# A change to a kernel

A Trainium2 kernel in Tile. Each change is traced through the code before it is run; then its result is given, and at the end why.

## The inputs

From the reference program:

~~~python
D_MODEL = 1024
BATCH = 1
SEQ = 2048
DEPTH = 2
N_A_LAYERS = DEPTH // 2
N_B_LAYERS = DEPTH - N_A_LAYERS
SSM_EXPAND = 2
D_INNER = SSM_EXPAND * D_MODEL
SSM_HEAD_DIM = 64
SSM_HEADS = D_INNER // SSM_HEAD_DIM
SSM_GROUPS = 4
SSM_STATE = 128
CONV_WIDTH = 4
CHUNK = 256
CONV_DIM = D_INNER + 2 * SSM_GROUPS * SSM_STATE
SSM_IN_DIM = D_INNER + CONV_DIM + SSM_HEADS
MLA_HEADS = 16
QK_NOPE = 64
QK_ROPE = 32
V_HEAD = 64
Q_LORA = 384
KV_LORA = 256
ROPE_BASE = 10000.0
Q_BLOCK = 128
MLA_IN_DIM = Q_LORA + MLA_HEADS * V_HEAD
EPS = 1e-6
kernel_name = "yoco_mamba2_mla_hybrid"
~~~

The reference program's inputs, by name, type and shape:

~~~text
x: float32 [1, 2048, 1024]
positions: int32 [1, 2048]
g_pre: float32 [2, 1024]
ssm_w_in: float32 [1, 1024, 5152]
ssm_conv_w: float32 [1, 4, 3072]
ssm_conv_b: float32 [1, 3072]
ssm_dt_bias: float32 [1, 32]
ssm_A_log: float32 [1, 32]
ssm_D: float32 [1, 32]
ssm_g_out: float32 [1, 2048]
ssm_w_out: float32 [1, 2048, 1024]
kv_g_in: float32 [1024]
kv_w_down: float32 [1024, 288]
kv_g_latent: float32 [256]
kv_w_up: float32 [256, 2048]
mla_w_in: float32 [1, 1024, 1408]
mla_g_q: float32 [1, 384]
mla_w_uq: float32 [1, 384, 1536]
mla_w_out: float32 [1, 1024, 1024]
g_final: float32 [1024]
~~~

## The kernel

This version passes the check below. Parts that the changes do not touch are left out, as marked.

~~~python
from contextlib import ExitStack, nullcontext
from itertools import zip_longest
import numpy as np
import concourse.bass as bass
import concourse.tile as tile
from concourse import mybir
from concourse._compat import with_exitstack
F32 = mybir.dt.float32
F32R = mybir.dt.float32r
BF16 = mybir.dt.bfloat16
F16 = mybir.dt.float16
I32 = mybir.dt.int32
AF = mybir.ActivationFunctionType
ALU = mybir.AluOpType
AX = mybir.AxisListType
PSUM = bass.MemoryType.PSUM
DRAM = bass.MemoryType.DRAM
P = 128
T = 2048
D = 1024
DI = 2048
G = 4
H = 32
NH = 16
EPS = 1e-6
TB = 512
NB = T // TB
KD = D // P
NEG = -1.0e30
WRAW = 5
WSP = 5
AHEAD = 10
UPS = (0, 1, 2, 3, 6, 4, 5)
SZ = 4
EV0 = ['big', 'Xp', 'big', 'Sp', 'wsp']
EV1 = ['big', 'yT', 'Xp', 'big', 'Sp']
HELD = 3
READY = 8
ROOM = 1700, 1300, 900
TURN = 3
MSCALE = 64.0
LIFT = 2.75
MAGIC = 12582912.0
XSCALE = 1024.0
CSCALE = 2048.0
TINY = 2.0 ** -100
TWO_PI = 6.283185307179586
PI_LO = 3.1415925
INV = [
# ... lines 50 to 54 left out
PACKED = (("ident", P), ("triu", P), ("mask", P), ("g0", KD), ("go", 16), ("cw", 96), ("cb", 24),
          ("g1", KD), ("gk", KD), ("gkl", 2), ("gqs", 3), ("inv", 1),
          ("dtb", H), ("ea", H), ("Dsk", H))
PACK = sum(n for _, n in PACKED)
C1, C2, C3 = 6.28125, 1.93500518798828125e-3, 3.01991598196e-7
class Net:
    def __init__(self, tc, a):
        self.tc, self.nc, self.a = tc, tc.nc, a
        self.n = 0
        self.late = ["y", "Xd", "st0", "st1", "y", "Xd", "st2", "st3"]
    def name(self, s):
        self.n += 1
        return f"{s}_{self.n}"
    def t(self, pool, tag, shape, dt=F32, bufs=None):
        return pool.tile(shape, dt, name=self.name(tag), tag=tag, bufs=bufs)
    def mm3(self, out, l_hi, l_lo, r_hi, r_lo, start, stop):
        mm = self.nc.tensor.matmul
        mm(out, l_hi, r_hi, start=start, stop=False)
        mm(out, l_hi, r_lo, start=False, stop=False)
        mm(out, l_lo, r_hi, start=False, stop=stop)
    def sweep(self, nk, banks, weights, product, evacuate):
# ... lines 76 to 79 left out
        for n, (k, i) in enumerate(order):
# ... lines 81 to 85 left out
            if n % ni == ni - 1:
                yield
    def split(self, hi, lo, src, scale=None):
        nc = self.nc
        if scale is None:
            nc.scalar.activation(hi, src, AF.Copy)
            nc.vector.tensor_tensor(lo, src, hi.bitcast(F32), ALU.subtract)
        else:
            nc.scalar.activation(hi, src, AF.Copy, scale=scale)
            nc.vector.scalar_tensor_tensor(lo, src, scale, hi.bitcast(F32), ALU.mult, ALU.subtract)
    def pair16(self, hi, lo, src, scale=1.0):
        self.nc.scalar.activation(hi, src, AF.Copy, scale=scale)
        self.nc.vector.scalar_tensor_tensor(lo, src, scale, hi, ALU.mult, ALU.subtract)
    def kept(self, d, k, made, last):
        if k not in made:
            with self.tc.high_priority(AHEAD):
                c = min(2, last - k)
                u = self.t(self.wp, "wsp", [P, c, 2, d.shape[3]], F16, bufs=WSP)
                self.nc.sync.dma_start(u, d[k:k + c].rearrange("k p s c -> p k s c"))
            for j in range(c):
                made[k + j] = u[:, j, 0], u[:, j, 1]
        return made[k]
    def kept_late(self, d):
        with self.tc.high_priority(AHEAD):
            tag = self.late[0]
            self.late = self.late[1:] + self.late[:1]
            u = self.t(self.sp, tag, [P, 2, TB], F16, bufs=1 if tag[:2] == "st" else 2)
            self.nc.sync.dma_start(u, d)
        return u[:, 0], u[:, 1]
    def powers(self, ss, n, up, down):
        v = self.nc.vector
        ps = self.t(self.pp, "tr", [P, TB], bufs=4)
# ... lines 118 to 128 left out
    def w_in(self, kind, g, k):
        w = self.a["ssm_w_in"][k * P:(k + 1) * P]
        if kind == 0:
            return w[:, DI + DI:DI + DI + 1024].rearrange("p (n q c) -> p n q c", n=2, q=G)[:, :, g, :]
        c0 = (2 - kind) * DI + g * 512
        return w[:, c0:c0 + 512]
# ... lines 135 to 138 left out
        def fetch(kind, i, per):
            x, n = place(kind), D // per
            for j in range(per):
                d = x[:, j * n:(j + 1) * n]
                nc.sync.dma_start(d.rearrange("p (n c) -> p n c", n=2) if kind == 0 else d,
                                  self.w_in(kind, g, per * i + j))
                if hold:
                    self.held[kind, g, per * i + j] = d
            return x
# ... lines 148 to 159 left out
        lo, hi = kinds[0], kinds[-1] + 1
# ... lines 161 to 167 left out
    def settle(self):
        for d, u in self.owed:
            self.nc.sync.dma_start(d, u)
        self.owed = []
# ... lines 172 to 213 left out
    def rows_rms(self, tiles, junk, width):
        nc = self.nc
        ms = self.t(self.sm, "ms", [P, 4])
        for i, (x, j) in enumerate(zip(tiles, junk)):
            nc.scalar.activation(j, x, AF.Square, scale=float(width) ** -0.5,
                                 accum_out=ms[:, i:i + 1])
        return self.rsqrt(self.sm, ms[:, :len(tiles)], len(tiles))
    def transposed(self, tiles, k, tag="tr"):
        ps = self.t(self.pp, tag, [P, TB], bufs=4)
        for i, x in enumerate(tiles):
            self.nc.tensor.transpose(ps[:, i * P:(i + 1) * P], x[:, k * P:(k + 1) * P], self.ident)
        return ps
    def constants(self, cp):
        nc, a = self.nc, self.a
        self.pack = cp.tile([P, PACK], F32, name="pack")
        self.idb = cp.tile([P, P], BF16, name="idb")
        self.mk = cp.tile([P, P], BF16, name="mk")
        at = 0
        for name, n in PACKED:
            setattr(self, name, self.pack[:, at:at + n])
            at += n
    def layer_constants(self, cp):
# ... lines 236 to 240 left out
        self.ones_r = cp.tile([P, P], F32R, name="ones")
        self.ones = self.ones_r.bitcast(F32)
        nc.vector.memset(self.ones, 1.0)
        self.halo = cp.tile([P, 24, 3], F32, name="halo")
        nc.vector.memset(self.halo, 0.0)
        self.halfpi = cp.tile([P, 1], F32, name="halfpi")
        nc.vector.memset(self.halfpi, TWO_PI / 4)
        self.wdt = cp.tile([P, KD, 2, H], F16, name="wdt")
        self.up, self.down = (cp.tile([P, G, 3], F32, name=n) for n in ("up", "down"))
        gu = self.t(self.sm, "hs", [P, 53], bufs=1)
        self.gu = gu[:, 0:6 * KD].rearrange("p (g n k) -> p g n k", g=2, n=3)
        self.half = cp.tile([P, G], F32, name="half")
        self.xdown = cp.tile([P, 1], F32, name="xdown")
        self.gou, self.wod = (cp.tile([P, n], F32, name=m) for m, n in (("gou", 16), ("wod", G)))
        self.ku = cp.tile([P, 1], F32, name="ku")
        self.gains = cp.tile([P, 2 * KD + 2 + 3 + 2], F32, name="gains")
# ... lines 257 to 260 left out
        self.mdown = cp.tile([P, 5], F32, name="mdown")
        self.kdown, self.qdown, self.ddown, self.gdown, self.ghalf = (self.mdown[:, i:i + 1] for i in range(5))
        self.dtdown = cp.tile([P, 1], F32, name="dtdown")
# ... lines 264 to 281 left out
    def layers(self):
        with ExitStack() as ctx:
            tc = self.tc
            early = ExitStack()
            self.hh = early.enter_context(tc.tile_pool(name="hh", bufs=8, side="right"))
            self.wp = ctx.enter_context(tc.tile_pool(name="wp", bufs=4))
            self.sp = ctx.enter_context(tc.tile_pool(name="sp", bufs=2))
            cp = ctx.enter_context(tc.tile_pool(name="fc", bufs=1))
            self.fd = ctx.enter_context(tc.tile_pool(name="fd", bufs=2, space=DRAM))
            self.mamba(cp)
            self.mla(early)
    def mamba(self, cp):
# ... lines 294 to 303 left out
        def later(kind):
            return self.t(self.hh, "hx", [P, D], bufs=4)
        def together(*parts):
            for group in zip_longest(*parts):
                yield
        def beneath(part, *others):
            for _ in part:
                for other in others:
                    next(other, None)
                yield
        def behind(part, n):
            for _ in range(n):
                yield
            yield from part
# ... lines 318 to 324 left out
        def thinned(part, n):
            for m, _ in enumerate(part):
                yield
                if m % n == n - 1:
                    yield
        background = thinned(self.second_weights(), 2)
        for n, (b, g) in enumerate(items):
# ... lines 332 to 341 left out
            if n + 1 < len(items):
# ... lines 343 to 349 left out
                parts += [beneath(self.xbc(*items[n + 1]), beside, fresh),
                          beneath(self.zgate(*items[n + 1]), beside, turned)]
                if b < 2 or (b, g) == (NB - 1, G - 2):
                    parts.append(beside)
                total += 24
# ... lines 355 to 357 left out
            if g == G - 2:
                parts.append(turned)
                total += 2
                if b + 1 < NB:
                    parts.append(self.steps(b + 1))
                    total += 1
            scan, done, step = self.ssd(b, g), 0, 0
            for part in parts:
                for _ in part:
                    step += 1
                    while done * total < 20 * step and done < 20:
                        next(scan, None)
                        done += 1
            for _ in scan:
                pass
        self.tail = self.outp(*items[-1])
    def second_weights(self):
# ... lines 375 to 377 left out
        def make(todo):
            raws = []
            for m, (src, gain, d) in enumerate(todo):
# ... lines 381 to 384 left out
                if owed:
                    self.nc.sync.dma_start(*owed.pop())
                n = src.shape[1]
                u = self.t(self.wp, "wraw", [P, 2, n], F16, bufs=WRAW)
                self.pair16(u[:, 0], u[:, 1], raws[m][:, :n], gain)
                owed.append((d, u))
                yield
        def rows(w, k, c0, n):
            return w[k * P:(k + 1) * P, c0:c0 + n]
        w_in = a["mla_w_in"]
        todo = [(rows(w_in, k, 384, TB), self.g1u[:, k:k + 1], self.wg_d[0][k]) for k in range(KD)]
        todo += [(rows(a["kv_w_down"], k, 0, 288), self.gku[:, k:k + 1], self.wd_d[k]) for k in range(KD)]
        todo += [(rows(w_in, k, 0, 384), self.g1u[:, k:k + 1], self.wq_d[k]) for k in range(KD)]
        todo += [(rows(a["kv_w_up"], k, n * TB, TB), self.gklu[:, k:k + 1], self.wu_d[n][k])
                 for n in range(2) for k in range(2)]
        yield from make(todo)
        yield from self.value_weights(owed)
        todo = [(rows(a["mla_w_uq"], k, n * TB, TB), self.gqu[:, k:k + 1], self.wu_d[4 + n][k])
                for n in (2, 0, 1) for k in range(3)]
        todo += [(rows(w_in, k, 384 + TB, TB), self.g1u[:, k:k + 1], self.wg_d[1][k]) for k in range(KD)]
        yield from make(todo)
        self.nc.sync.dma_start(*owed.pop())
        yield
    def value_weights(self, owed):
        nc, v = self.nc, self.nc.vector
        for n in range(2):
            cs = slice(1024 + n * 512, 1536 + n * 512)
            raw = [self.t(self.wp, "wraw", [P, TB], bufs=WRAW) for _ in range(2)]
            for k in range(2):
                nc.sync.dma_start(raw[k], self.a["kv_w_up"][k * P:(k + 1) * P, cs])
            if owed:
                nc.sync.dma_start(*owed.pop())
            yield
            u = [self.t(self.wp, "wraw", [P, TB], F32R, bufs=WRAW) for _ in range(2)]
            for k in range(2):
                nc.scalar.activation(u[k], raw[k], AF.Abs, scale=self.gkl[:, k:k + 1])
            yield
            ps = self.t(self.pp, "tr", [P, TB], bufs=4)
            for k in range(2):
                nc.tensor.matmul(ps, self.ones_r, u[k], start=k == 0, stop=k == 1)
            x = self.t(self.sp, "cacc", [P, TB], bufs=2)
            v.tensor_scalar(x, ps, TINY, None, ALU.max)
            e = self.t(self.sp, "craw", [P, TB], I32, bufs=3)
            v.tensor_scalar(e, x.bitcast(I32), 23, None, ALU.logical_shift_right)
            f = self.t(self.sp, "cacc", [P, TB], I32, bufs=2)
            v.tensor_scalar(f, e, -1, 264, ALU.mult, ALU.add)
            v.tensor_scalar(f, f, 23, None, ALU.logical_shift_left)
            v.tensor_scalar(e[0:1], e[0:1], -25, None, ALU.add)
            v.tensor_scalar(e[0:1], e[0:1], 23, None, ALU.logical_shift_left)
            v.tensor_scalar(e[0:1].bitcast(F32), e[0:1].bitcast(F32), self.gdown[0:1], None, ALU.mult)
            nc.sync.dma_start(self.us_d[n * 512:(n + 1) * 512], e[0:1, :].bitcast(F32))
            for k in range(2):
                nc.gpsimd.tensor_tensor(raw[k], raw[k], f.bitcast(F32), ALU.mult)
            yield
            for k in range(2):
                w = self.t(self.wp, "wraw", [P, 2, TB], F16, bufs=WRAW)
                self.pair16(w[:, 0], w[:, 1], raw[k], self.gklv[:, k:k + 1])
                owed.append((self.wu_d[2 + n][k], w))
                yield
                nc.sync.dma_start(*owed.pop())
    def second_powers(self):
        nc, v, a = self.nc, self.nc.vector, self.a
        ss, first = self.t(self.sm, "hs", [P, 53], bufs=1), (0, 4, 13, 21, 45)
        def rows(w, k, c0, n):
            return w[k * P:(k + 1) * P, c0:c0 + n]
        pieces = [(rows(a["kv_w_up"], k, c * TB, TB), self.gkl[:, k:k + 1], ((0, 0, TB),))
                  for k in range(2) for c in range(2)]
        pieces += [(rows(a["mla_w_uq"], k, c * TB, TB), self.gqs[:, k:k + 1], ((1, 0, TB),))
                   for k in range(3) for c in range(3)]
        pieces += [(rows(a["kv_w_down"], k, 0, 288), self.gk[:, k:k + 1], ((2, 0, 256), (4, 256, 288)))
                   for k in range(KD)]
        pieces += [(rows(a["mla_w_in"], k, c0, n), self.g1[:, k:k + 1], ((3, 0, n),))
                   for k in range(KD) for c0, n in ((0, 384), (384, TB), (896, TB))]
        at, raws = list(first), []
        for m, (src, gain, sums) in enumerate(pieces):
            while len(raws) < min(m + 3, len(pieces)):
                raws.append(self.t(self.wp, "wraw", [P, TB], bufs=WRAW))
                ahead = pieces[len(raws) - 1][0]
                nc.sync.dma_start(raws[-1][:, :ahead.shape[1]], ahead)
            for i, lo, hi in sums:
                nc.scalar.activation(self.t(self.sp, "yt", [P, D], BF16, bufs=2)[:, lo:hi], raws[m][:, lo:hi],
                                     AF.Square, scale=gain, accum_out=ss[:, at[i]:at[i] + 1])
                at[i] += 1
# ... lines 468 to 479 left out
        ps = self.t(self.pp, "tr", [P, TB], bufs=4)
        nc.tensor.matmul(ps[:, 0:2], self.ones, x, start=True, stop=True)
        e = self.t(self.sm, "he", [P, 3], I32, bufs=1)
        v.tensor_copy(x, ps[:, 0:2])
        v.tensor_scalar(e[:, 0:2], x.bitcast(I32), 23, None, ALU.logical_shift_right)
        v.tensor_tensor(e[:, 2:3], e[:, 1:2], e[:, 0:1], ALU.subtract)
        v.tensor_scalar(e[:, 2:3], e[:, 2:3], 508, None, ALU.add)
        v.tensor_scalar(e[:, 2:3], e[:, 2:3], 2, None, ALU.logical_shift_right)
# ... lines 488 to 500 left out
    def load_x(self, b, src):
# ... lines 502 to 506 left out
        for c in range(4):
            for i, x in enumerate(xs):
                v = x[:, c * D // 4:(c + 1) * D // 4]
                if i == 3:
                    nc.scalar.activation(v, v, AF.Copy, scale=r[:, i:i + 1])
                else:
                    nc.vector.tensor_scalar(v, v, r[:, i:i + 1], None, ALU.mult)
    def prep(self, b):
        xs = self.xn.pop(b)
        self.xT[b] = []
        for k in range(KD):
            ps = self.transposed(xs, k)
            u = self.t(self.xq, "xT", [P, 2, TB], F16, bufs=8)
            self.pair16(u[:, 0, :], u[:, 1, :], ps, XSCALE)
            self.xT[b].append(u)
            if k % 4 == 3:
                yield
# ... lines 524 to 539 left out
    def fill(self, b):
        self.xT[b] = []
        for k in range(KD):
            u = self.t(self.xq, "xT", [P, 2, TB], F16, bufs=8)
            self.nc.sync.dma_start_transpose(u, self.xp_d[b][:, k * 2 * P:(k + 1) * 2 * P])
            self.xT[b].append(u)
            yield
    def xbc(self, b, g):
        nc, xT = self.nc, self.xT[b]
        outs = []
        for kind, chans, tag, bufs in ((0, [16 + g, 20 + g], "BC", 4), (1, [4 * g + j for j in range(4)], "xs", 8)):
            banks, made = [self.t(self.pp, "mm", [P, TB], bufs=4) for _ in chans], {}
            def weights(k):
                return self.wpair(b, kind, g, k, made)
            def product(bank, k, i, w, start, stop):
                s = slice(i * P, (i + 1) * P)
                self.mm3(bank, w[0][:, s], w[1][:, s], xT[k][:, 0, :], xT[k][:, 1, :], start, stop)
            def evacuate(bank, i):
                ch = chans[i]
                raw = self.t(self.sp, "craw", [P, TB + 3], bufs=3)
# ... lines 560 to 573 left out
    def zgate(self, b, g):
        nc, xT = self.nc, self.xT[b]
        banks, out, made = [self.t(self.pp, "mm", [P, TB], bufs=4) for _ in range(4)], [], {}
        def weights(k):
            return self.wpair(b, 2, g, k, made)
        def product(bank, k, i, w, start, stop):
            s = slice(i * P, (i + 1) * P)
            self.mm3(bank, xT[k][:, 0, s], xT[k][:, 1, s], *w, start, stop)
        def evacuate(bank, i):
            sz = self.t(self.sp, "sz", [P, TB], bufs=SZ)
            nc.scalar.activation(sz, bank, AF.Tanh, scale=self.half[:, g:g + 1])
            nc.vector.scalar_tensor_tensor(sz, sz, 1.0, bank, ALU.add, ALU.mult)
            out.append(sz)
        yield from self.sweep(KD, banks, weights, product, evacuate)
        self.sz[b, g] = out
    def rows_out(self, g, n, j):
        r0 = g * 512 + j * P
        return self.a["ssm_w_out"][r0:r0 + P, n * TB:(n + 1) * TB]
# ... lines 592 to 634 left out
    def outp(self, b, g):
# ... lines 636 to 641 left out
        for n in range(2):
            banks = [self.t(self.pp, "mm", [P, TB], bufs=4) for _ in range(4)]
            made = {}
            def weights(j):
                return self.w_out(b, g, n, j, made)
            def product(bank, j, i, w, start, stop):
                self.mm3(bank, yT[i][:, 0, j, :], yT[i][:, 1, j, :], *w, start, stop)
            def evacuate(bank, i):
                hv = hs[i][:, n * 512:(n + 1) * 512]
                nc.vector.scalar_tensor_tensor(hv, bank, rr[:, i:i + 1], hv, ALU.mult, ALU.add)
# ... lines 652 to 655 left out
    def steps(self, b):
        nc, v, xT = self.nc, self.nc.vector, self.xT[b]
        ps = self.t(self.pp, "tr", [P, TB], bufs=4)
# ... lines 659 to 665 left out
        ps = self.t(self.pp, "tr", [P, TB], bufs=4)
# ... lines 667 to 671 left out
        def tmp(tag):
            return self.t(self.sp, tag, [P, P])
        def b4(x):
            return x.unsqueeze(1).to_broadcast([P, 4, H])
        def v4(x):
            return x.rearrange("p (c h) -> p c h", c=4)
# ... lines 678 to 693 left out
        ps = self.t(self.pp, "tr", [P, TB], bufs=4)
# ... lines 695 to 705 left out
        d = self.fd.tile([P, P], F32, name=self.name("cumT"), tag="cumT")
# ... lines 707 to 709 left out
    def ssd(self, b, g):
# ... lines 711 to 716 left out
        def v8(x):
            return x.rearrange("p (h d) -> p h d", h=8)
        def pair(tag, n, bufs):
            return self.t(self.sp, tag, [P, 2, n], F32R, bufs=bufs)
        def halves(u, x):
            act(u[:, 0], x, AF.Copy)
            nc.gpsimd.tensor_tensor(u[:, 1], x, u[:, 0].bitcast(F32), ALU.subtract)
            return u
        def turn(y):
            ps = self.t(self.pp, "tr", [P, TB], bufs=4)
            for j in range(4):
                nc.tensor.transpose(ps[:, j * P:(j + 1) * P], y[:, j * P:(j + 1) * P], self.ident)
            u = self.t(self.sp, "yT", [P, 2, 4, P], F16 if b else F32R, bufs=4)
            (self.pair16 if b else self.split)(u[:, 0], u[:, 1], ps.rearrange("p (j t) -> p j t", j=4))
            self.yT[b, g].append(u)
# ... lines 732 to 734 left out
        for c in range(4):
            s = slice(c * P, (c + 1) * P)
            h0 = c * H + g * 8
            def heads(x):
                return x[:, h0:h0 + 8].unsqueeze(2).to_broadcast([P, 8, 64])
            first = b == 0 and c == 0
            last = b == NB - 1 and c == 3
            def between():
                pi = self.t(self.pp, "tr", [P, TB], bufs=4)
                self.mm3(pi, Ct[:, 0], Ct[:, 1], old[:, 0], old[:, 1], True, True)
                t = self.t(self.sp, "yt", [P, TB], bufs=2)
                v.tensor_tensor(v8(t), v8(pi), heads(ecum), ALU.mult)
                return t
            E = self.t(self.sp, "big", [P, D], bufs=2).rearrange("p (h t) -> p h t", h=8)
# ... lines 749 to 757 left out
            CB = self.t(self.sp, "CB", [P, P], bufs=2)
# ... lines 759 to 833 left out
    def ev(self, dt=F32R):
        self.evs = self.evs[1:] + self.evs[:1]
        tag = self.evs[0]
        if tag == "wsp":
            return self.t(self.wp, tag, [P, 2, TB], dt, bufs=WSP)
        bufs = {"big": 2, "yT": 4}.get(tag, 1)
        return self.t(self.sp, tag, [P, 2, TB], dt, bufs=bufs)
    def mla(self, early):
        def go(part, n=99):
            for _ in range(n):
                if next(part, self) is self:
                    break
# ... lines 846 to 907 left out
    def rope(self, p1, p2, cos, sin, d1, d2, n, t0, scale=1.0):
        nc, v = self.nc, self.nc.vector
        for pa, fa, pb, fb, op, d in ((p1, cos, p2, sin, ALU.subtract, d1), (p1, sin, p2, cos, ALU.add, d2)):
            x = self.t(self.sp, "cacc", [P, TB], bufs=2)
            y = self.t(self.sp, "craw", [P, TB], bufs=3)
            v.tensor_tensor(x[:n], pa[:n], fa[:n], ALU.mult)
            v.tensor_tensor(y[:n], pb[:n], fb[:n], ALU.mult)
            v.tensor_tensor(x[:n], x[:n], y[:n], op)
            u = self.ev(F16)
            self.pair16(u[:n, 0, :], u[:n, 1, :], x[:n], scale)
            nc.gpsimd.dma_start(d[:, :, t0:t0 + TB], u[:n])
    def token_gemm(self, xT, w, width, tag):
        banks = [self.t(self.pp, tag, [P, TB], bufs=4) for _ in range(4)]
        for k in range(KD):
            u = w(k)
            for i in range(4):
                s = slice(i * P, (i + 1) * P)
                self.mm3(banks[i][:, :width], xT[k][:, 0, s], xT[k][:, 1, s],
                         u[0][:, :width], u[1][:, :width], k == 0, k == KD - 1)
        return banks
    def latent(self, banks, width, total, down):
        nc = self.nc
        raw = [self.t(self.sp, "xs", [P, TB], bufs=8) for _ in range(4)]
        for i in range(4):
            nc.scalar.activation(raw[i][:, :total], banks[i][:, :total], AF.Copy, scale=down)
        nrm = [x[:, :width] for x in raw]
        r = self.rows_rms(nrm, [self.t(self.sp, "yt", [P, D], BF16, bufs=2)[:, :width] for _ in raw], width)
        for i in range(4):
            nc.vector.tensor_scalar(nrm[i], nrm[i], r[:, i:i + 1], None, ALU.mult)
        return nrm, raw
    def turned(self, nrm, scale, tag):
        out = []
        for k in range(nrm[0].shape[1] // P):
            ps = self.transposed(nrm, k)
            u = self.t(self.sp, tag, [P, 2, TB], F16, bufs=4)
            self.pair16(u[:, 0], u[:, 1], ps, scale)
            out.append((u[:, 0], u[:, 1]))
        return out
    def mla_kv_down(self, b, tables):
        nc, made = self.nc, {}
        banks = self.token_gemm(self.xT[NB + b], lambda k: self.kept(self.wd_d, k, made, KD), 288, "mm")
        nrm, raw = self.latent(banks, 256, 288, self.ddown)
        yield
        self.cT = self.turned(nrm, CSCALE, "BC")
        pk = []
        for j in range(2):
            ps = self.t(self.pp, "tr", [P, TB], bufs=4)
            for i in range(4):
                nc.tensor.transpose(ps[0:16, i * P:(i + 1) * P], raw[i][:, 256 + 16 * j:272 + 16 * j], self.ident)
            pk.append(ps)
        self.rope(pk[0], pk[1], *tables, self.kr_d[0:16], self.kr_d[16:32], 16, b * TB, self.ku[:16])
    def mla_cq(self, b):
        made = {}
        banks = self.token_gemm(self.xT[NB + b], lambda k: self.kept(self.wq_d, k, made, KD), 384, "tr")
        nrm, _ = self.latent(banks, 384, 384, self.gdown)
        yield
        self.qT += self.turned(nrm, XSCALE, "yT")
    def mla_gate(self, b, n):
        nc, v, xT, t0, made = self.nc, self.nc.vector, self.xT[NB + b], b * TB, {}
        banks = [self.t(self.pp, "mm" if n == 0 else "tr", [P, TB], bufs=4) for _ in range(4)]
        def weights(k):
            return self.kept_late(self.wg_d[n][k]) if b + n else self.kept(self.wg_d[n], k, made, KD)
        def product(bank, k, i, w, start, stop):
            s = slice(i * P, (i + 1) * P)
            self.mm3(bank, w[0][:, s], w[1][:, s], xT[k][:, 0, :], xT[k][:, 1, :], start, stop)
        def evacuate(bank, i):
            sz = self.t(self.sp, "xs", [P, TB], bufs=8)
            nc.scalar.activation(sz, bank, AF.Tanh, scale=self.ghalf)
            v.scalar_tensor_tensor(sz, sz, 1.0, bank, ALU.add, ALU.mult)
            r0 = n * 512 + i * P
            (nc.sync if b == NB - 1 else nc.gpsimd).dma_start(self.gate_d[r0:r0 + P, t0:t0 + TB], sz)
        yield from self.sweep(KD, banks, weights, product, evacuate)
    def mla_up(self, b, tables):
        nc, cT, t0 = self.nc, self.cT, b * TB
        def bank(tag):
            return self.t(self.pp, tag, [P, TB], bufs=4)
        def chan(xT, u, i, tag):
            ps, s = bank(tag), slice(i * P, (i + 1) * P)
            for k, x in enumerate(xT):
                self.mm3(ps, u[k][0][:, s], u[k][1][:, s], x[0], x[1], k == 0, k == len(xT) - 1)
            return ps
        def out(ps, d, scale):
            u = self.ev(F16)
            self.pair16(u[:, 0, :], u[:, 1, :], ps, scale)
            nc.gpsimd.dma_start(d[:, :, t0:t0 + TB], u)
        def groups():
            for n in UPS:
                made, nk = {}, 2 if n < 4 else 3
                yield n, [self.kept(self.wu_d[n], k, made, nk) for k in range(nk)]
        todo = groups()
        ahead = next(todo)
        while ahead:
            (n, w), ahead = ahead, next(todo, None)
            qT = self.qT
            for i in range(2 if n == 6 else 4):
                r0 = n % 2 * 512 + i * P
                if n < 2:
                    out(chan(cT, w, i, "tr"), self.kn_d[r0:r0 + P], self.kdown)
                elif n < 4:
                    ps, s = bank("tr"), slice(i * P, (i + 1) * P)
                    for k in range(2):
                        self.mm3(ps, cT[k][0][:, s], cT[k][1][:, s], *w[k], k == 0, k == 1)
                    u = self.ev(F16).rearrange("p a b -> p (a b)")
                    uv = u.rearrange("p (h s d) -> p h s d", h=8, s=2)
                    self.pair16(uv[:, :, 1, :], uv[:, :, 0, :], ps.rearrange("p (h d) -> p h d", h=8), 2.0 ** -15)
                    c0 = (n - 2) * 1024
                    nc.gpsimd.dma_start(self.v_d[t0 + i * P:t0 + (i + 1) * P, c0:c0 + 1024], u)
                elif n < 6:
                    out(chan(qT, w, i, "mm"), self.qn_d[r0:r0 + P], self.qdown)
                else:
                    self.rope(chan(qT, w, i, "mm"), chan(qT, w, i + 2, "mm"), *tables, self.q1_d[i * P:(i + 1) * P],
                              self.q2_d[i * P:(i + 1) * P], P, t0, self.qdown)
                yield
    def open_heads(self):
        nc = self.nc
        self.tail = ExitStack()
        self.hp = self.tail.enter_context(
            self.tc.tile_pool(name="hp", bufs=2, side="right", reuse_waits="tile"))
        kv = [self.t(self.hp, f"K{i}", [P, 4 * T], F16, bufs=1) for i in range(2)]
        self.keys = [u[0:98, 0:2 * T].rearrange("p (s t) -> p s t", s=2) for u in kv]
        self.vals = [u[:, 2 * T:2 * T + T // P * 130].rearrange("p (k d) -> p k d", d=130) for u in kv]
        self.quer = {}
        for i in range(2):
            at = 2 * T + T // P * 130
            Q = self.quer[0, i] = kv[i][0:98, at:at + 2 * TB].rearrange("p (s t) -> p s t", s=2)
            self.fill_q(Q, 0, i)
            nc.gpsimd.memset(self.keys[i][96:98, 0, :], MSCALE)
            nc.gpsimd.memset(self.vals[i][:, :, 128:130], 2.0 ** -14)
        self.load_k(0, 0, NB - 1)
    def load_vq(self):
        self.load_k(0, NB - 1, NB)
        self.load_v(0)
    def load_k(self, h, lo, hi):
        nc, ts, K = self.nc, slice(lo * TB, hi * TB), self.keys[h % 2]
        nc.sync.dma_start(K[0:64, :, ts], self.kn_d[h * 64:(h + 1) * 64, :, ts])
        nc.sync.dma_start(K[64:96, :, ts], self.kr_d[:, :, ts])
    def load_v(self, h):
        V = self.vals[h % 2]
        self.nc.sync.dma_start(V[:, :, 0:128], self.v_d[:, h * P:(h + 1) * P].rearrange("(k p) d -> p k d", p=P))
    def load_q(self, h, n):
        Q = self.quer[h, n] = self.t(self.xq, "xT", [98, 2, TB], F16, bufs=8)
        self.fill_q(Q, h, n)
    def fill_q(self, Q, h, n):
        nc, ts = self.nc, slice(n * TB, (n + 1) * TB)
        nc.sync.dma_start(Q[0:64], self.qn_d[h * 64:(h + 1) * 64, :, ts])
        nc.sync.dma_start(Q[64:80], self.q1_d[h * 16:(h + 1) * 16, :, ts])
        nc.sync.dma_start(Q[80:96], self.q2_d[h * 16:(h + 1) * 16, :, ts])
    def load_wo(self, k):
        raw = self.t(self.wo, "wr", [P, 2, TB], bufs=4)
        self.nc.sync.dma_start(raw.rearrange("p n c -> p (n c)"), self.a["mla_w_out"][k * P:(k + 1) * P, :])
        self.wraw.append(raw)
    def attention(self):
        with ExitStack() as ctx:
            self.wo = self.tail.enter_context(self.tc.tile_pool(name="wo", bufs=1, side="right", reuse_waits="tile"))
            self.wraw = []
            sp = ctx.enter_context(self.tc.tile_pool(name="asp", bufs=2, reuse_waits="tile"))
            self.ap = ctx.enter_context(self.tc.tile_pool(name="ap", bufs=2, space=PSUM, reuse_waits="tile"))
            with self.tc.manual_schedule(engines={mybir.EngineType.PE}):
                self.heads(sp)
    def cuts(self, qb, j):
        kv = qb * TB + (j + 1) * P
        return [(at, min(TB, kv - at)) for at in range(0, kv, TB)]
    def raise_fence(self, fence):
        self.nc.gpsimd.memset(fence[:, :TB], -LIFT)
        self.nc.gpsimd.tensor_scalar(fence[:, TB:], self.mk, -LIFT, None, ALU.add)
        return fence
    def peaks(self, s, Q, K, fence, junk, peak, i, j, last):
        w = K.shape[1]
        self.nc.tensor.matmul(s[:, :w], Q[0:96], K[0:96], start=True, stop=True)
        at = TB + P - w if last else 0
        self.nc.vector.tensor_tensor_reduce(
            junk[:, :w], s[:, :w], fence[:, at:at + w], -1.0 / MSCALE, peak[:, i - 1, j:j + 1] if i else 3.0e38,
            ALU.add, ALU.min, accum_out=peak[:, i, j:j + 1])
    def turn_peaks(self, n, e, u, r):
        nc = self.nc
        nc.scalar.activation(u[:, 0:4], e, AF.Copy)
        nc.gpsimd.tensor_tensor(u[:, 4:8], e, u[:, 0:4], ALU.subtract)
        nc.vector.transpose(r, u)
        nc.sync.dma_start(self.m_d[n], r)
    def rows(self, n, Q):
        rows = self.m_d[n].rearrange("(g r) q -> r g q", r=32)
        for k in range(2):
            self.nc.sync.dma_start(Q[96 + k:97 + k, 0, :].rearrange("p (j g q) -> p j g q", j=4, q=32),
                                   rows[4 * k:4 * k + 4].unsqueeze(0))
    def first_maxima(self):
        nc = self.nc
# ... lines 1094 to 1100 left out
        peak = misc[:, at + 192:at + 288].bitcast(F32).rearrange("p (n i j) -> p n i j", n=3, i=4)
        nc.gpsimd.memset(turned, 0.0)
        ts = slice(2 * TB, 3 * TB)
        nc.sync.dma_start(Q2[0:64], self.qn_d[0:64, 0, ts])
        nc.sync.dma_start(Q2[64:80], self.q1_d[0:16, 0, ts])
        nc.sync.dma_start(Q2[80:96], self.q2_d[0:16, 0, ts])
        K = self.keys[0]
        for n in range(3):
            Q = Q2 if n == 2 else self.quer[0, n][:, 0]
            for j in range(4):
                parts = self.cuts(n, j)
                for i, (c0, w) in enumerate(parts):
                    s = self.t(self.pp, "mm", [P, TB], bufs=4)
                    self.peaks(s, Q[:, j * P:(j + 1) * P], K[:, 0, c0:c0 + w], fence, junk, peak[:, n], i, j,
                               i == len(parts) - 1)
                    if j < 3 or i < len(parts) - 1:
                        yield
            self.turn_peaks(n, peak[:, n, n], turned[:, 32 * n:32 * n + 32], rT[:, 32 * n:32 * n + 32])
            if n < 2:
                self.rows(n, self.quer[0, n])
            yield
    def heads(self, sp):
        nc, v, act, mm = self.nc, self.nc.vector, self.nc.scalar.activation, self.nc.tensor.matmul
        keys, vals, quer = self.keys, self.vals, self.quer
        turned = [self.t(sp, f"nm{i}", [P, 32], F16, bufs=1) for i in range(3)]
        for u in turned:
# ... lines 1127 to 1133 left out
        for n, (h, qb) in enumerate(jobs):
            for j in range(4):
                parts = self.cuts(qb, j)
                for i, (c0, w) in enumerate(parts):
                    chunks.append((n, j, i, c0, w, i == len(parts) - 1))
                    cols.append(cols[-1] + w + 2 * P)
            ends.append(len(chunks))
        duos = [(n, kb) for n, (h, qb) in enumerate(jobs) for kb in range(0, 4 * qb + 4, 2)]
        due = [cols[ends[duos[min(i + (READY if i > 8 else 3), len(duos) - 1)][0]]] for i in range(len(duos))]
        for i in range(len(duos) - 2, -1, -1):
            n, kb = duos[i + 1]
            left = kb - 4 * jobs[n][1]
            due[i] = max(due[i], due[i + 1] - (ROOM[0] if left < 0 else ROOM[1 + left // 2]))
        peak, outs, pairs = {}, {}, {}
        def bank():
            return self.t(self.ap, "s", [P, TB], bufs=6)
        def maxima(n, j, i, c0, w, last):
            h, qb = jobs[n]
            if (j, i) == (0, 0):
                peak[n] = self.t(sp, "mx", [P, 4, 4], bufs=4)
                if n + 2 < len(jobs):
                    self.load_q(*jobs[n + 2])
            Q, K, qs = quer[h, qb], keys[h % 2], slice(j * P, (j + 1) * P)
            junk = self.t(sp, "junk", [P, TB], BF16, bufs=1)
            self.peaks(bank(), Q[:, 0, qs], K[:, 0, c0:c0 + w], fence, junk, peak[n], i, j, last)
            if last and j == 3:
                self.turn_peaks(n, peak.pop(n)[:, i], turned[n % 3], self.t(sp, "rT", [P, 32], F16, bufs=2))
                self.rows(n, quer[h, qb])
        def scores(n, kb):
            h, qb = jobs[n]
            Q, K = quer[h, qb], keys[h % 2]
            x = self.t(sp, "x", [P, 2 * TB], bufs=4)
# ... lines 1166 to 1168 left out
            for b in range(2):
                j = max(kb + b - 4 * qb, 0)
                ks, c = slice((kb + b) * P, (kb + b + 1) * P), slice(j * P, TB)
                s = bank()[:, c]
                mm(s, K[0:98, 0, ks], Q[0:98, 0, c], start=True, stop=False)
                mm(s, K[0:96, 0, ks], Q[0:96, 1, c], start=False, stop=False)
                mm(s, K[0:96, 1, ks], Q[0:96, 0, c], start=False, stop=kb < 4 * qb)
                if kb >= 4 * qb:
                    mm(s[:, 0:P], self.mk, self.idb, start=False, stop=True)
                o = x[:, TB:2 * TB - j * P] if b else x[:, c]
                act(o, s, AF.Exp)
                ends.append(j * P)
                if b == 0:
                    yield
            at, end = ends[0], 2 * TB - ends[1]
            act(u[:, 0, at:end], x[:, at:end], AF.Copy)
            if made == len(chunks):
                lows(u, x, at, TB, v)
                lows(u, x, TB, end, nc.gpsimd)
            elif kb < 4 * qb:
                lows(u, x, at, end, nc.gpsimd)
            else:
                fresh.append((u, x, at, end, v))
        def lows(u, x, at, end, engine):
            cut = [at, TB, end] if engine is nc.gpsimd and at < TB else [at, end]
            for a, b in zip(cut, cut[1:]):
                engine.tensor_tensor(u[:, 1, a:b], x[:, a:b], u[:, 0, a:b], ALU.subtract)
        def values(n, kb, u):
            h, qb = jobs[n]
            V = vals[h % 2]
            if kb == 0:
                outs[n] = self.t(self.ap, "o", [P, 4, P], bufs=2)
            for b in range(2):
                k = kb + b
                jj = max(k - 4 * qb, 0)
                for j in range(jj, 4):
                    o = outs[n][:, j]
                    at = TB + (j - jj) * P if b else j * P
                    hi, lo = u[:, 0, at:at + P], u[:, 1, at:at + P]
                    mm(o[:, 0:64], hi, V[:, k, 0:64], start=k == 0 and j == 0, stop=False, skip_group_check=True)
                    mm(o[:, 0:65], hi, V[:, k, 64:129], start=False, stop=False, skip_group_check=True)
                    mm(o[:, 0:65], lo, V[:, k, 64:129], start=False, stop=k == 4 * qb + j, skip_group_check=True)
                if b == 0:
                    yield
            if kb == 4 * qb + 2:
                finish(n)
            if kb == 4 * NB - 2 and h + 2 < NH:
                self.load_k(h + 2, 0, NB)
                self.load_v(h + 2)
        def finish(n):
            h, qb = jobs[n]
            O = outs.pop(n)
            ri = self.t(sp, "ri", [P, 4], bufs=2)
            v.reciprocal(ri, O[:, :, 64])
            if (h // 2, qb) not in pairs:
                pairs[h // 2, qb] = self.t(sp, "Op", [P, 4, 2, 64], bufs=6)
            v.tensor_tensor(pairs[h // 2, qb][:, :, h % 2, :], O[:, :, 0:64],
                            ri.unsqueeze(2).to_broadcast([P, 4, 64]), ALU.mult)
            if h % 2:
                later.append((step[0] + TURN, lambda: store(h, qb)))
        def store(h, qb):
            op = pairs.pop((h // 2, qb))
            ps = bank()
            for j in range(4):
                nc.tensor.transpose(ps[:, j * P:(j + 1) * P], op[:, j].rearrange("p h d -> p (h d)"), self.ident)
            o = self.t(sp, "Os", [P, TB], bufs=2)
            act(o, ps, AF.Copy)
            r0 = (h // 2) * P
            done = nc.sync.dma_start(self.o_d[r0:r0 + P, qb * TB:(qb + 1) * TB], o)
            if h == NH - 3:
                with self.tc.issue_after(done.ins):
                    self.load_wo(qb)
        step, later, held, fresh, made = [0], [], [], [], ends[2]
        self.load_k(1, 0, NB)
        self.load_v(1)
        def waiting():
            for at, f in list(later):
                if at <= step[0]:
                    later.remove((at, f))
                    f()
        def some(due):
            nonlocal made
            while cols[made] < due:
                maxima(*chunks[made])
                made += 1
        for i, (n, kb) in enumerate(duos):
            step[0] = i
            old, base = fresh[:], cols[made]
            fresh.clear()
            first = scores(n, kb)
            second = values(*held.pop(0)) if len(held) > HELD - 1 and i >= HELD else iter(())
            next(first, None)
            some(base + (due[i] - base) // 4)
            next(second, None)
            some(base + (due[i] - base) // 2)
            next(first, None)
            some(base + (due[i] - base) * 3 // 4)
            while old:
                lows(*old.pop(0))
            next(second, None)
            waiting()
            some(due[i])
        while fresh:
            lows(*fresh.pop(0))
        while held:
            step[0] += 1
            for _ in values(*held.pop(0)):
                pass
            waiting()
# ... lines 1278 to 1280 left out
    def back(self):
        nc, a, v, hp = self.nc, self.a, self.nc.vector, self.hp
        with ExitStack() as ctx:
            sp = ctx.enter_context(self.tc.tile_pool(name="bsp", bufs=2, reuse_waits="tile"))
            self.sp = sp
            us = self.t(self.sm, "us", [P, KD])
            nc.sync.dma_start(us, self.us_d.rearrange("(k p) -> p k", p=P))
            W = []
            def weights(k):
                if 2 <= k < 6:
                    W.append(self.t(self.wo, "W", [P, 2, 2, TB], F32R, bufs=4))
                elif k % 2 == 0:
                    pair = self.t(hp, f"K{k // 6}", [P, 2, 2, 2, TB], F32R, bufs=1)
                    W.extend((pair[:, 0], pair[:, 1]))
                hi, lo = W[k][:, :, 0], W[k][:, :, 1]
                nc.scalar.activation(hi, self.wraw[k], AF.Copy)
                v.tensor_tensor(lo, self.wraw[k], hi.bitcast(F32), ALU.subtract)
                if k + 4 < KD:
                    self.load_wo(k + 4)
            def gated(b, k):
                early = b == 0 and k < 2
                ts, rows = slice(b * TB, (b + 1) * TB), slice(k * P, (k + 1) * P)
                if early:
                    s = self.t(self.xq, "xT", [P, 2, TB], bufs=8)
                else:
                    s = self.t(sp, "os", [P, 2, TB], bufs=3)
                o, gt = s[:, 0], s[:, 1]
                nc.sync.dma_start(o, self.o_d[rows, ts])
                nc.sync.dma_start(gt, self.gate_d[rows, ts])
                v.scalar_tensor_tensor(o, o, us[:, k:k + 1], gt, ALU.mult, ALU.mult)
                u = self.t(self.xq, "xT", [P, 2, TB], F32R, bufs=8) if early else \
                    self.t(sp, "oT", [P, 2, TB], F32R, bufs=9)
                self.split(u[:, 0, :], u[:, 1, :], o)
                return u
            def bank(n):
                return self.t(self.pp, ("mm", "tr")[n], [P, TB], bufs=4)
            def products(ps, u, k, i, n):
                s = slice(i * P, (i + 1) * P)
                self.mm3(ps, u[:, 0, s], u[:, 1, s], W[k][:, n, 0], W[k][:, n, 1], k == 0, k == KD - 1)
            def residual(h, ps, n):
                hv = h[:, n * 512:(n + 1) * 512]
                v.tensor_tensor(hv, hv, ps, ALU.add)
            def final(b, tiles, at):
                r = self.rows_rms(tiles, [self.t(sp, "junk", [P, D], BF16, bufs=2) for _ in tiles], D)
                for i, h in enumerate(tiles):
                    r0 = b * TB + (at + i) * P
                    v.scalar_tensor_tensor(h, h, r[:, i:i + 1], gf, ALU.mult, ALU.mult)
                    nc.sync.dma_start(a["out"][r0:r0 + P, :], h)
            def rows(b):
                hs = [self.t(sp, "h", [P, D], bufs=5) for _ in range(4)]
                for i in range(4):
                    r0 = b * TB + i * P
                    nc.sync.dma_start(hs[i], self.h_d[r0:r0 + P, :])
                return hs
            banks = {(n, i): bank(n) for n in range(2) for i in range(4)}
            for k in range(KD):
                weights(k)
# ... lines 1338 to 1341 left out
                if k == 2:
                    gf = sp.tile([P, D], F32, name="gf")
                    nc.sync.dma_start(gf, a["g_final"].partition_broadcast(P))
            hs = rows(0)
            for b in range(1, NB):
                oT = []
                for n in range(2):
# ... lines 1349 to 1354 left out
                oT += [gated(b, k) for k in range(6, KD)]
                hs = rows(b)
                if b < NB - 1:
                    for n in range(2):
                        for i in range(4):
                            banks[n, i] = bank(n)
                        for k in range(KD):
                            for i in range(4):
                                products(banks[n, i], oT[k], k, i, n)
            for i, h in enumerate(hs):
                ms = self.t(sp, "ms", [P, 2], bufs=2)
                for n in range(2):
                    ps, hv = bank(n), h[:, n * 512:(n + 1) * 512]
                    for k in range(KD):
                        products(ps, oT[k], k, i, n)
                    residual(h, ps, n)
                    nc.scalar.activation(self.t(sp, "junk", [P, D], BF16, bufs=2)[:, :512], hv, AF.Square,
                                         scale=float(D) ** -0.5, accum_out=ms[:, n:n + 1])
                    if n == 0:
                        v.tensor_tensor(hv, hv, gf[:, :512], ALU.mult)
                v.tensor_tensor(ms[:, 0:1], ms[:, 0:1], ms[:, 1:2], ALU.add)
                r = self.rsqrt(self.sm, ms[:, 0:1], 1)
                lo, hi, r0 = h[:, :512], h[:, 512:], (NB - 1) * TB + i * P
                nc.scalar.activation(lo, lo, AF.Copy, scale=r)
                nc.sync.dma_start(a["out"][r0:r0 + P, :512], lo)
                v.scalar_tensor_tensor(hi, hi, r, gf[:, 512:], ALU.mult, ALU.mult)
                nc.sync.dma_start(a["out"][r0:r0 + P, 512:], hi)
    def run(self):
        tc = self.tc
        with ExitStack() as whole:
            cp = whole.enter_context(tc.tile_pool(name="const", bufs=1))
            dp = whole.enter_context(tc.tile_pool(name="dram", bufs=1, space=DRAM))
            banks = ExitStack()
            self.pp = banks.enter_context(tc.tile_pool(name="pp", bufs=4, space=PSUM, reuse_waits="tile"))
            self.sm = whole.enter_context(tc.tile_pool(name="sm", bufs=4))
            self.constants(cp)
            self.h_d = dp.tile([T, D], F32, name="h_d")
            self.gate_d = dp.tile([D, T], F32, name="gate_d")
            self.o_d = dp.tile([D, T], F32, name="o_d")
            self.xp_d = [dp.tile([TB, 2 * D], F16, name=f"xp{b}_d") for b in range(2 * NB)]
            self.m_d = dp.tile([NH * NB, P, 32], F16, name="m_d")
            self.qn_d = dp.tile([1024, 2, T], F16, name="qn_d")
            self.q1_d = dp.tile([256, 2, T], F16, name="q1_d")
            self.q2_d = dp.tile([256, 2, T], F16, name="q2_d")
            self.kn_d = dp.tile([1024, 2, T], F16, name="kn_d")
            self.kr_d = dp.tile([32, 2, T], F16, name="kr_d")
            self.v_d = dp.tile([T, 2048], F16, name="v_d")
            self.wd_d = dp.tile([KD, P, 2, 288], F16, name="wd_d")
            self.wq_d = dp.tile([KD, P, 2, 384], F16, name="wq_d")
            self.wg_d = [dp.tile([KD, P, 2, TB], F16, name=f"wg{n}_d") for n in range(2)]
            self.wu_d = [dp.tile([2 if n < 4 else 3, P, 2, TB], F16, name=f"wu{n}_d") for n in range(7)]
            self.us_d = dp.tile([1024], F32, name="us_d")
            self.wi_d = [dp.tile([G, KD // 2, P, 2, 2, n], F16, name=f"wi{i}_d") for i, n in enumerate((256, 512, 512))]
            self.wo_d = dp.tile([G, 2, 2, P, 2, 2, TB], F16, name="wo_d")
            self.xq = whole.enter_context(tc.tile_pool(name="xq", bufs=8, side="right"))
            self.layers()
            banks.close()
            self.attention()
            self.pp = banks.enter_context(tc.tile_pool(name="pe", bufs=4, space=PSUM, reuse_waits="tile"))
            self.back()
            banks.close()
            self.tail.close()
def layout(x, positions, g_pre, ssm_w_in, ssm_conv_w, ssm_conv_b, ssm_dt_bias, ssm_A_log, ssm_D,
           ssm_g_out, ssm_w_out, kv_g_in, kv_w_down, kv_g_latent, kv_w_up, mla_w_in, mla_g_q,
           mla_w_uq, mla_w_out, g_final):
    def cols(v):
        return np.asarray(v).reshape(-1, P).T
# ... lines 1422 to 1424 left out
    pack = {
        "ident": np.eye(P, dtype=np.float32),
        "triu": (i[:, None] <= i[None, :]).astype(np.float32),
        "mask": np.where(i[:, None] >= i[None, :], 0.0, NEG).astype(np.float32),
        "inv": np.tile(np.array(INV, np.float32), P // 16)[:, None],
# ... lines 1430 to 1432 left out
        "dtb": np.tile(np.asarray(ssm_dt_bias), (P, 1)), "ea": np.tile(np.asarray(ssm_A_log), (P, 1)),
        "Dsk": np.tile(np.asarray(ssm_D), (P, 1)),
# ... lines 1435 to 1447 left out
def kernel(**inputs):
# ... lines 1449 to 1453 left out
    for k, v in arrays.items():
        aps[k] = nc.dram_tensor(f"in_{k}_dram", v.shape, mybir.dt.from_np(v.dtype), kind="ExternalInput").ap()
    aps["out"] = nc.dram_tensor("out_0_dram", (T, D), F32, kind="ExternalOutput").ap()
# ... lines 1457 to 1461 left out
~~~

## The check

Each version is built for the chip and then run in the instruction-level simulator with its race detector on. The run must end, and the outputs must be finite and agree with the reference within bounds. A version can fail by a data race, a semaphore race, a deadlock, NaN or inf, wrong values, a read of memory that it has not written, or a refusal by the build. The simulator fills memory that was never written with NaN and refuses most reads of bytes that still belong to an earlier tile. Tile gives a tile its slot at its first write; tiles of one tag take their slots in the order in which the code first writes them, while other ready work may be reordered; a deadlock over slots is found when the kernel is built.

## Change 1, to the kernel above

~~~diff
--- before.py
+++ after.py
@@ -1221,20 +1221,18 @@
             ri = self.t(sp, "ri", [P, 4], bufs=2)
             v.reciprocal(ri, O[:, :, 64])
             if (h // 2, qb) not in pairs:
-                pairs[h // 2, qb] = self.t(sp, "Op", [P, 4, 2, 64], bufs=6)
-            v.tensor_tensor(pairs[h // 2, qb][:, :, h % 2, :], O[:, :, 0:64],
-                            ri.unsqueeze(2).to_broadcast([P, 4, 64]), ALU.mult)
+                pairs[h // 2, qb] = self.t(sp, "Op", [P, 4, 2, P], F16, bufs=6)
+            o = self.t(sp, "On", [P, 4, 64], bufs=3)
+            v.tensor_tensor(o, O[:, :, 0:64], ri.unsqueeze(2).to_broadcast([P, 4, 64]), ALU.mult)
+            hi, lo = (pairs[h // 2, qb][:, :, m, h % 2 * 64:(h % 2 + 1) * 64] for m in range(2))
+            act(hi, o, AF.Copy)
+            nc.gpsimd.tensor_tensor(lo, o, hi, ALU.subtract)
             if h % 2:
                 later.append((step[0] + TURN, lambda: store(h, qb)))
         def store(h, qb):
-            op = pairs.pop((h // 2, qb))
-            ps = bank()
-            for j in range(4):
-                nc.tensor.transpose(ps[:, j * P:(j + 1) * P], op[:, j].rearrange("p h d -> p (h d)"), self.ident)
-            o = self.t(sp, "Os", [P, TB], bufs=2)
-            act(o, ps, AF.Copy)
-            r0 = (h // 2) * P
-            done = nc.sync.dma_start(self.o_d[r0:r0 + P, qb * TB:(qb + 1) * TB], o)
+            op, c0 = pairs.pop((h // 2, qb)), (h // 2) * 2 * P
+            done = nc.sync.dma_start(self.o_d[qb][:, c0:c0 + 2 * P].rearrange("(j p) c -> p j c", p=P),
+                                     op.rearrange("p j m c -> p j (m c)"))
             if h == NH - 3:
                 with self.tc.issue_after(done.ins):
                     self.load_wo(qb)
@@ -1305,8 +1303,10 @@
                 else:
                     s = self.t(sp, "os", [P, 2, TB], bufs=3)
                 o, gt = s[:, 0], s[:, 1]
-                nc.sync.dma_start(o, self.o_d[rows, ts])
+                z = self.t(sp, "oz", [P, 2, TB], F16, bufs=3)
+                nc.sync.dma_start_transpose(z, self.o_d[b][:, 2 * k * P:2 * (k + 1) * P])
                 nc.sync.dma_start(gt, self.gate_d[rows, ts])
+                nc.gpsimd.tensor_tensor(o, z[:, 0], z[:, 1], ALU.add)
                 v.scalar_tensor_tensor(o, o, us[:, k:k + 1], gt, ALU.mult, ALU.mult)
                 u = self.t(self.xq, "xT", [P, 2, TB], F32R, bufs=8) if early else \
                     self.t(sp, "oT", [P, 2, TB], F32R, bufs=9)
@@ -1390,7 +1390,7 @@
             self.constants(cp)
             self.h_d = dp.tile([T, D], F32, name="h_d")
             self.gate_d = dp.tile([D, T], F32, name="gate_d")
-            self.o_d = dp.tile([D, T], F32, name="o_d")
+            self.o_d = [dp.tile([TB, 2 * D], F16, name=f"o{b}_d") for b in range(NB)]
             self.xp_d = [dp.tile([TB, 2 * D], F16, name=f"xp{b}_d") for b in range(2 * NB)]
             self.m_d = dp.tile([NH * NB, P, 32], F16, name="m_d")
             self.qn_d = dp.tile([1024, 2, T], F16, name="qn_d")
~~~

### Trace

1. The hunks, in order.
- `finish`: tag "Op" goes from [P,4,2,64] F32 to [P,4,2,P] F16, bufs=6. A new tag "On" is [P,4,64] F32, bufs=3. A ScalarE copy writes `hi` in F16, and a GpSimd subtract writes `lo`.
- `store`: the four PE transposes, one "s" bank and tag "Os" go. One DMA writes `self.o_d[qb][:, c0:c0+2P]`.
- `gated`: new tag "oz" is [P,2,TB] F16, bufs=3. A transposing DMA fills it, and a GpSimd add writes `o`.
- `run`: `o_d` becomes NB DRAM tiles of [TB, 2D] F16.

2. Space in attention. "Op" held 4·2·64·4 = 2048 bytes and now holds 4·2·128·2 = 2048. "On" adds 3·1024 = 3072 and "Os" frees 2·2048 = 4096. The pool shrinks by 1024 bytes.

3. Space in `back`.
- `xq` 8·4096 = 32768, `hp` 2·16384 = 32768, `wo` 4·4096 + 4·8192 = 49152.
- `bsp`: "os" 12288, "oT" 36864, "junk" 4096, "h" 20480, "gf" at two slots 8192, "ms" about 64, "oz" 6144; together 88128.
- `const`: pack 646·4 = 2584, plus 512 for `idb` and `mk`.
- The sum is 205912 bytes against about 212992, which leaves some 7 KB for `sm`, whose printed tags are a few hundred bytes in all. Helper tags in `rsqrt` are left out. Nothing printed exceeds the limit.

4. Do the layouts agree? For h=0, qb=0, `hi` goes to `[:, :, 0, 0:64]` and `lo` to `[:, :, 1, 0:64]`. For h=1 the slices are 64:128. In `store`, h=1 gives c0=0; h=7 gives c0=768; h=15 gives c0=1792, ending at 2048 = 2D. Row j·128+p is the query and column c0+m·128+c is the channel. `gated` takes columns 256k to 256k+256 for k = 0..7, the range written by pair h//2 = k. The shape [512,256] into [128,2,512] F16 is the one `fill` uses. z[:,0] is then hi and z[:,1] is lo for channels kP+c, matching `us[:, k]` and `gate_d[rows, ts]`.

5. Are the operands legal? `O` is PSUM and is read by VectorE into "On" in SBUF. The GpSimd subtract and add touch SBUF tiles only, so the ban on GpSimd in PSUM is not broken. The transpose is 2-byte, writes SBUF, has 512 rows (a multiple of 16), and is issued from SP; the Trainium skill's DMA page asks for these.

6. Could two transposing streams overlap? The new transposes are on `nc.sync`, as are those in `fill`. No printed line issues one from ScalarE or GpSimd, so there is one stream.

7. Slots and ordering. `pairs` is filled at even h and popped TURN steps after odd h, with four qb live per head pair and 6 slots, as before. "On" is read by the ScalarE copy and GpSimd subtract, then released; 3 slots suffice. In `store`, the DMA reads bytes whose writers are ScalarE and GpSimd, and Tile tracks both. The waits removed with the PE transposes concerned "s", "Os" and PE's reads of "Op". `done.ins` still exists for `issue_after`. Other readers of `o_d` would sit in left-out lines 1349 to 1354; no guess is made.

8. Does the normalised output fit in F16? This is the new storage type, whose largest finite value is 65504. Formerly the value stayed F32 from PSUM to `gated`. The scale must be formed from the V path.

9. Weight scale in `value_weights`. `ps` is a column's sum of |w·gkl|. Its exponent field is e = 127+L. `f` is (264−e)<<23, i.e. 2^(137−e) = 2^(10−L), so the scaled column sum lies in [2^10, 2^11). `pair16` then multiplies by `gklv`, whose definition is not printed; call gklv/gkl = r.

10. Can r be found from the rest? The latent is scaled by CSCALE = 2^11, so bank = v·2^(21−L)·r. `mla_up` scales by 2^-15, so stored V = v·2^(6−L)·r. `open_heads` sets columns 128:130 to 2^-14, and `values` puts the sum of p·2^-14 in `O[:, :, 64]`. `reciprocal` and the multiply give v·2^(6−L+14)·r = v·2^(20−L)·r. `us` is 2^(e−25−127) = 2^(L−25) times `gdown`, and the gate is (1+tanh)·bank = 2·silu/`gdown`. The product is v·silu·r·2^(20−25+1) = v·silu·r/16. W is used unscaled in `back`, so a passing kernel needs r = 16.

11. A cross-check on r = 16: column sums become [2^14, 2^15), below 65504. With |latent| ≤ sqrt(256) = 16, stored V is at most 2^4·2^11·2^15·2^-15 = 2^15. That fits F16, a coherent bound for V itself. The quotient, though, is 2^14 larger.

12. Real numbers. Take a column of 256 roughly Gaussian weights with absolute sum near 1400 before r. The deviation is about 1400/(256·0.8) = 6.9, and its dot product with a unit-rms latent is about 16·6.9 = 110. Times 2^11, times 2^-15, times 16 gives stored V of about 110. Query 0 attends only key 0, so its quotient is V·2^14, about 110·16384 = 1.8 million, some 27 times 65504. Even with r = 1 it would be about 113000, still over. Uniform averaging over n keys shrinks it by sqrt(n), so several hundred queries per head stay over.

13. Does a line lower it before the cast? `act(hi, o, AF.Copy)` has no scale, and the 2^-14 memset is untouched. The softmax factor and LIFT cancel in the quotient. So `hi` overflows to inf. Then `lo` = o − inf = −inf.

14. What follows. Both are stored in `o_d[0]` and transposed. `z[:, 0] + z[:, 1]` is inf − inf = NaN, which spreads through `us`, the gate, `split` and the matmul into whole rows of `out`. A saturating cast would instead give wrong values; the Trainium skill does not state the overflow rule for this cast.

15. Weighing: layout, slots, transposing stream and operands show no fault on printed lines, and space has a few KB of margin. The range failure occurs on every schedule, from the first finished query block. The forecast is non-finite values, with finite wrong values as the lesser possibility.

Verdict before the run: it produces NaN or inf (chance of passing: 5 in 100).

### Result

The version produced NaN or inf.

~~~text
NonfiniteError: Op_4164_21930 has 31942 nonfinite elements, 97.479248046875%
~~~

## Trying a fix

Steps 10 to 13 found this. The 32768 elements behind 31942 and 97.479248046875% are one 128·4·64 slice of "Op", the F16 half that `finish` writes. The quotient must lose its 2^14 before the cast; the denominator column supplies that, and `us` must return it.

~~~diff
--- before.py
+++ after.py
@@ -430,5 +430,5 @@
             v.tensor_scalar(f, e, -1, 264, ALU.mult, ALU.add)
             v.tensor_scalar(f, f, 23, None, ALU.logical_shift_left)
-            v.tensor_scalar(e[0:1], e[0:1], -25, None, ALU.add)
+            v.tensor_scalar(e[0:1], e[0:1], -11, None, ALU.add)
             v.tensor_scalar(e[0:1], e[0:1], 23, None, ALU.logical_shift_left)
             v.tensor_scalar(e[0:1].bitcast(F32), e[0:1].bitcast(F32), self.gdown[0:1], None, ALU.mult)
@@ -1033,5 +1033,5 @@
             self.fill_q(Q, 0, i)
             nc.gpsimd.memset(self.keys[i][96:98, 0, :], MSCALE)
-            nc.gpsimd.memset(self.vals[i][:, :, 128:130], 2.0 ** -14)
+            nc.gpsimd.memset(self.vals[i][:, :, 128:130], 1.0)
         self.load_k(0, 0, NB - 1)
     def load_vq(self):
~~~

The quotient becomes an average of stored V, bounded near 2^15 by step 11, so `hi` and `lo` stay finite. `us` grows by exactly 2^14, keeping the final scale; its exponent field stays at least 16. No tile or wait is added. Remaining risks are left-out readers of `us_d` or `o_d`, the F16 pair's precision, and the transposing loads in `gated`, which the first failure kept from being reached. Chance of passing: 84 in 100.

The patched version passed the check.

The run confirms that the two lines cure the fault: quotient, final scale and the new path through `gated` all pass. The patched version was not run on a chip. The two lines ran only together, so neither is proven alone. The 2^15 bound in the forecast rests on r = 16, which step 10 infers because the `gklv` lines are left out. No overlap and no part of the change is given up.

## Why change 1 failed

The deciding rule is F16's range: it ends at 65504. With 2^-14 in the normaliser column, any average of stored V of magnitude above about 4 leaves that range in `act(hi, o, AF.Copy)`. The rule shows in the code's arithmetic and in the message. Before change 1, "Op" and `o_d` were F32, where 2^14 is harmless.

On a chip. Whether its cast gives inf or clamps is not stated, but either loses the value, so a chip would be harmed too.

The trace in hindsight. The forecast was right. Steps 10 to 13 decided it. Step 12 is false in "The deviation is about 1400/(256·0.8) = 6.9"; it is 6.8, giving about 109, still some 27 times 65504. The factor r = 16 was inferred, since the `gklv` lines are left out, and the weights in step 12 were assumed; the share of nonfinite elements shows that nearly all of that slice lay outside F16's range, but does not measure how far. Step 14 left open whether the cast saturates; in the simulator it does not. The inf − inf in `gated` does not show in the run, whose message stops at "Op". The space doubt of step 3 is closed by the patched version, which was built with the same tiles. Step 6 rests on the printed lines: nothing shown says that the check would detect two overlapping transposing streams.

To carry over. When an intermediate moves from F32 to F16, follow every scale into that tile, including one hidden in a normaliser column behind a reciprocal, and compare its magnitude with 65504.
